# Conditioned two-layer block with latent attention, state-space scan and routed experts

A Trainium2 kernel in Tile, and a series of changes to it. Each change is traced through the code, then its result is given.

The kernel runs attention, a feed-forward layer, a state-space layer and eight routed experts over 256 tokens, and Tile supplies every wait between engines. Most weights are streamed by DMA from `SP`, split into a rounded high part and a remainder by `A.copy` and `V.tensor_sub`, and multiplied in three matmuls that add up in PSUM. In the expert part PSUM is shared out by `psum(ctx, a=4, y=2, t=2)`, and a `Ticks` schedule places the experts' evacuations, transposes and scatters between weight chunks, in part those of the next expert. The last expert's result is added to `x_tok` in four "a" banks called `fin`, from which the normalised rows go to `out`. If an expert has more than 128 tokens, a dynamic loop inside `tc.If(count > P)` serves the rest, and the rows are normalised and written again.

## The inputs

The reference program's inputs, by name, type and shape:

~~~text
x: float32 [1, 256, 1024]
c: float32 [1, 1024]
positions: int32 [1, 256]
ada_w: float32 [2, 1024, 6144]
ada_b: float32 [2, 6144]
norm_g: float32 [2, 2, 1024]
mla_w_in: float32 [1, 1024, 672]
mla_q_norm: float32 [1, 384]
mla_kv_norm: float32 [1, 256]
mla_w_uq: float32 [1, 384, 1536]
mla_w_ukv: float32 [1, 256, 2048]
mla_w_out: float32 [1, 1024, 1024]
ssm_w_in: float32 [1, 1024, 5152]
ssm_conv_w: float32 [1, 4, 3072]
ssm_conv_b: float32 [1, 3072]
ssm_dt_bias: float32 [1, 32]
ssm_a_log: float32 [1, 32]
ssm_d: float32 [1, 32]
ssm_norm: float32 [1, 2048]
ssm_w_out: float32 [1, 2048, 1024]
ffn_w_gate: float32 [1, 1024, 2816]
ffn_w_up: float32 [1, 1024, 2816]
ffn_w_down: float32 [1, 2816, 1024]
moe_w_router: float32 [1, 1024, 8]
moe_w_gate: float32 [1, 8, 1024, 2816]
moe_w_up: float32 [1, 8, 1024, 2816]
moe_w_down: float32 [1, 8, 2816, 1024]
final_norm: float32 [1024]
~~~

## The kernel

This version passes the check below. Parts that the changes do not touch are left out, as marked.

~~~python
import math
from contextlib import ExitStack
import numpy as np
import concourse.bass as bass
import concourse.tile as tile
from concourse import mybir
from concourse.bass import ds
from concourse._compat import with_exitstack
F32 = mybir.dt.float32
F32R = mybir.dt.float32r
I32 = mybir.dt.int32
U32 = mybir.dt.uint32
AF = mybir.ActivationFunctionType
ALU = mybir.AluOpType
AX = mybir.AxisListType
PSUM = bass.MemoryType.PSUM
P = 128
S = 256
D = 1024
DC = D // P
EPS = 1e-6
NH, NOPE, ROPE, VD = 16, 64, 32, 64
QL, KVL = 384, 256
DFF = 2816
DI = 2048
SH, SHD, SG, SN = 32, 64, 4, 128
HPG = SH // SG
NE = 8
ATT_SCALE = (NOPE + ROPE) ** -0.5
NEG = -1.0e30
MAGIC = 12582912.0
C_ID, C_FREQ, C_V, C_U, C_IOTA, C_ROT = 0, 128, 129, 257, 385, 514
NCONST = 642
NMORE = 2
# ... lines 35 to 47 left out
def rows(ap, n, off=0):
    return bass.AP(tensor=ap.tensor, offset=ap.offset + off, ap=[[P, n], [1, P]])
def bcast(ap, n, off=0, parts=P):
    return bass.AP(tensor=ap.tensor, offset=ap.offset + off, ap=[[0, parts], [1, n]])
@with_exitstack
def body(ctx: ExitStack, tc, x, c, positions, ada_w, ada_b, norm_g,
# ... lines 54 to 59 left out
    V, A, PE, G, SP = nc.vector, nc.scalar, nc.tensor, nc.gpsimd, nc.sync
    def mark(name, ap):
        if dbg is not None and name in dbg:
            SP.dma_start(dbg[name], ap)
    per = ctx.enter_context(tc.tile_pool(name="per", bufs=1, side="left"))
    rawp = ctx.enter_context(tc.tile_pool(name="rawp", bufs=8, side="left"))
    hlp = ctx.enter_context(tc.tile_pool(name="hlp", bufs=4, side="left"))
    xctx = ctx.enter_context(ExitStack())
    px = xctx.enter_context(tc.tile_pool(name="px", bufs=1, side="right"))
    dctx = ctx.enter_context(ExitStack())
    pd = dctx.enter_context(tc.tile_pool(name="pd", bufs=1, side="right"))
    nrm = dctx.enter_context(tc.tile_pool(name="nrm", bufs=2, side="right"))
    def scoped(ectx, name, bufs=1, side="right"):
        return ectx.enter_context(tc.tile_pool(name=name, bufs=bufs, side=side, reuse_waits="tile"))
    banks = {}
    def psum(ectx, **tags):
        pool = ectx.enter_context(tc.tile_pool(name="ps" + "_".join(tags), bufs=1, space=PSUM, reuse_waits="tile"))
        banks.clear()
        banks.update({t: (pool, t, n) for t, n in tags.items()})
    def pt(tag):
        pool, tag, n = banks[tag]
        return pool.tile([P, 512], F32, tag=tag, name=tag, bufs=n)
    extra, turn = [], [0]
    def raw(n):
        pool = rawp
        if extra:
            pool = rawp if turn[0] < 8 else extra[0]
            turn[0] = (turn[0] + 1) % (8 + NMORE)
        t = pool.tile([P, 2048], F32, tag="raw", name="raw")
        return t[:, :n]
    def load(ap, k):
        n = ap.shape[1]
        t = raw(k * n).rearrange("p (k n) -> p k n", k=k)
        SP.dma_start(t, ap.rearrange("(k p) n -> p k n", p=P))
        return t
    def load8(ap):
        return [load(ap[h * 512:(h + 1) * 512, :], 4) for h in range(2)]
    def hilo(n):
        hi = hlp.tile([P, 1024], F32R, tag="whi", name="whi")
        lo = hlp.tile([P, 1024], F32R, tag="wlo", name="wlo")
        return hi[:, :n], lo[:, :n]
    def packed(src):
        k, h, n = src.shape[1:]
        t = hlp.tile([P, 1024], F32, tag="whi", name="wcp")[:, :k * h * n]
        A.copy(t.rearrange("p (k h n) -> p k h n", k=k, h=h), src)
        return t.rearrange("p (k m) -> p k m", k=k)
    def split(hi, lo, src):
        A.copy(hi, src)
        V.tensor_sub(lo, src, hi)
    def parts(w):
        k, n = w.shape[1], w.shape[2]
        step = min(k, 1024 // n)
        res = []
        for k0 in range(0, k, step):
            hi, lo = hilo(step * n)
            hi = hi.rearrange("p (k n) -> p k n", k=step)
            lo = lo.rearrange("p (k n) -> p k n", k=step)
            split(hi, lo, w[:, k0:k0 + step, :])
            res += [(hi[:, i, :], lo[:, i, :]) for i in range(step)]
        return res
    def unit8(w, c0, n):
        return parts(w[0][:, :, c0:c0 + n]) + parts(w[1][:, :, c0:c0 + n])
    def cols(ws, sl):
        return [(hi[:, sl], lo[:, sl]) for hi, lo in ws]
    pctx = ctx.enter_context(ExitStack())
    psum(pctx, mm=5, n=2, m=1)
    cT = pd.tile([P, DC], F32, name="cT")
    SP.dma_start(cT, c.rearrange("o (k p) -> p (o k)", p=P))
    cond = pd.tile([P, DC], F32, name="cond")
    A.activation(cond, cT, AF.Silu)
    ones = per.tile([P, P], F32, name="ones")
    g2row = per.tile([P, D], F32, name="g2row")
    V.memset(ones, 1.0)
    eps_t = per.tile([P, 1], F32, name="eps_t")
    V.memset(eps_t, EPS)
    few = per.tile([P, 3], F32, name="few")
    warm, halfpi, zero = few[:, 0:1], few[:, 1:2], few[:, 2:3]
    V.memset(zero, 0.0)
    ej = per.tile([P, 2, S + 2 * NE], F32R, name="ej")
    uones = per.tile([P, 2, P], F32R, name="uones")
    V.memset(halfpi, math.pi / 2)
    cst = per.tile([P, NCONST], F32, name="cst")
    ident = cst[:, C_ID:C_ID + P]
    vecs = pd.tile([P, 3, P], F32, name="vecs")
    vecT = pd.tile([P, 3, P], F32, name="vecT")
    mod = pd.tile([P, 2, 48], F32, name="mod")
    def vec_block(b, n):
        ps = pt("n")
        PE.transpose(ps[:, :n], vecs[:n, b, :], ident[:n, :n])
        V.tensor_copy(vecT[:, b, :n], ps[:, :n])
    def ada_load(i, u):
        return load8(ada_w[i, :, u * 512:(u + 1) * 512])
    def ada_sum(w, acc):
        A.activation(acc, w[0][:, 0, :], AF.Copy, scale=cond[:, 0:1])
        for k in range(1, DC):
            V.scalar_tensor_tensor(acc, w[k // 4][:, k % 4, :], cond[:, k:k + 1], acc, op0=ALU.mult, op1=ALU.add)
    def ada_unit(i, u):
        acc = nrm.tile([P, 512], F32, tag="acc", name="acc")
        ada_sum(ada_load(i, u), acc)
        ps = pt("m")
        for m in range(4):
            PE.transpose(ps[:, m * P:(m + 1) * P], acc[:, m * P:(m + 1) * P], ident)
        dst = mod[:, i, 4 * u:4 * u + 4]
        for m in range(4):
            A.activation(acc[:, m * P:(m + 1) * P], ps[:, m * P:(m + 1) * P], AF.Copy,
                         accum_out=dst[:, m:m + 1])
        V.tensor_add(dst, dst, vecT[:, 0, 48 * i + 4 * u:48 * i + 4 * u + 4])
    def ada_sums(w):
        both = hlp.tile([P, 1024], F32, tag="wlo", name="acc2")
        acc = [both[:, z * 512:(z + 1) * 512] for z in range(2)]
        for k, wk in enumerate(t[:, k, :] for t in w for k in range(t.shape[1])):
            a = acc[k % 2]
            if k < 2:
                V.tensor_scalar(a, wk, cond[:, k:k + 1], None, op0=ALU.mult)
            else:
                V.scalar_tensor_tensor(a, wk, cond[:, k:k + 1], a, op0=ALU.mult, op1=ALU.add)
        return acc
    def ada_pair(u, sums, warm):
        ps = pt("m")
        for i, acc in enumerate(sums):
            keep_warm(warm[i])
            for z in range(2):
                for m in range(4):
                    c = 4 * i + m
                    PE.matmul(ps[:, c:c + 1], acc[z][:, m * P:(m + 1) * P], ones[:, 0:1],
                              start=z == 0 and c == 0, stop=z == 1, skip_group_check=True)
        four = lambda t: t.rearrange("p (i c) -> p i c", c=8)[:, :, 4 * u:4 * u + 4]
        V.tensor_add(four(mod[:, 0, 0:16]), ps[:, 0:8].rearrange("p (i c) -> p i c", c=4), four(vecT[:, 0, 0:16]))
    def keep_warm(n):
        ps = pt("mm") if n else None
        for _ in range(n):
            PE.matmul(ps[:, :P], ones, ones, start=True, stop=True)
    gsc = pd.tile([P, 2, 2, DC], F32, name="gsc")
    def make_gsc(i, t, k0=0, k1=DC):
        sc = mod[:, i, 24 * t + 8 + k0:24 * t + 8 + k1]
        g = vecT[:, 0, 96 + 16 * i + 8 * t + k0:96 + 16 * i + 8 * t + k1]
        V.scalar_tensor_tensor(gsc[:, i, t, k0:k1], sc, 1.0, g, op0=ALU.add, op1=ALU.mult)
    def rstd_cols(ps, src, nch, scale, newton=False):
        acc = nrm.tile([P, S], F32, tag="ss", name="ss")
        A.activation(acc, src(0), AF.Square)
        sqs = [acc]
        for k in range(1, nch):
            sq = nrm.tile([P, S], F32, tag="sq", name="sq")
# ... lines 203 to 213 left out
        rt = nrm.tile([P, 6], F32, tag="r", name="r")
# ... lines 215 to 226 left out
        return r
    def rstd_of(src, nch, scale, newton=False):
        ps = pt("n")
        return spread(ps, rstd_cols(ps, src, nch, scale, newton))
    def spread(ps, r):
        diag = nrm.tile([P, S], F32, tag="ss", name="diag")
        for j in range(2):
            V.tensor_scalar(diag[:, j * P:(j + 1) * P], ident, r[:, j:j + 1], None, op0=ALU.mult)
        PE.matmul(ps[:, :S], ones, diag, start=True, stop=True)
        return ps[:, :S]
    def x_rstd():
        return rstd_of(lambda k: xT[:, k, :], DC, 1.0 / D)
    def normmod(i, t, r=None, ks=range(DC), whole=None):
        r = x_rstd() if r is None else r
        for k in ks:
            g, sh = gsc[:, i, t, k:k + 1], mod[:, i, 24 * t + k:24 * t + k + 1]
            tt = nrm.tile([P, S], F32, tag="tt", name="tt")
            V.scalar_tensor_tensor(tt, xT[:, k, :], g, r, op0=ALU.mult, op1=ALU.mult)
            if whole is not None:
                A.activation(whole[:, k, :], tt, AF.Identity, bias=sh)
                continue
            a = A.activation(hT_hi[:, k, :], tt, AF.Identity, bias=sh)
            v = V.scalar_tensor_tensor(hT_lo[:, k, :], tt, sh, hT_hi[:, k, :], op0=ALU.add, op1=ALU.subtract)
        return None if whole is not None else (a, v)
    def behind(ectx, insts):
        for i in insts:
            ectx.enter_context(tc.issue_after(i.ins))
    def mm3(ps, pairs, first=True, last=True, skip=False):
        n = len(pairs)
        for i, ((whi, wlo), (ahi, alo)) in enumerate(pairs):
            PE.matmul(ps, whi, ahi, start=(first and i == 0), stop=False, skip_group_check=skip)
            PE.matmul(ps, whi, alo, start=False, stop=False, skip_group_check=skip)
            PE.matmul(ps, wlo, ahi, start=False, stop=(last and i == n - 1), skip_group_check=skip)
    def kouter(regions, act):
        n = len(act)
        for k in range(n):
            for ps, first, ws, sl in regions:
                mm3(ps, [((ws[k][0][:, sl], ws[k][1][:, sl]), act[k])], first=first and k == 0,
                    last=k == n - 1, skip=True)
    def halves(ps, ws):
        return [(ps[:, t * S:(t + 1) * S], t == 0, ws, slice(t * 128, (t + 1) * 128)) for t in range(2)]
    def resid(ps, k, i, t):
        V.scalar_tensor_tensor(xT[:, k, :], ps, mod[:, i, 24 * t + 16 + k:24 * t + 17 + k], xT[:, k, :],
                               op0=ALU.mult, op1=ALU.add)
    xT = px.tile([P, DC, S], F32, name="xT")
    wrt = pd.tile([P, DC, NE], F32, name="wrt")
    wrg = pd.tile([P, DC, NE], F32, name="wrg")
    lg0 = pd.tile([P, NE], F32, name="lg0")
    lg = pd.tile([P, 2, NE], F32, name="lg")
    rtok = pd.tile([P, 2], F32, name="rtok")
    with ExitStack() as lctx:
# ... lines 278 to 282 left out
        h32 = mh.tile([P, DC, S], F32, name="h32")
        def win_load(k0, n):
            return load(mla_w_in[0, k0 * P:(k0 + n) * P, :], n)
        SP.dma_start(cst[:, 0:C_V], consts[:, 0:C_V])
# ... lines 287 to 298 left out
        pos_i = mi.tile([P, S], I32, tag="t2", name="pos_i", bufs=2)
# ... lines 300 to 302 left out
        r = nrm.tile([P, 2], F32, tag="r", name="r")
# ... lines 304 to 325 left out
        def win_mm(k, regions):
            for ps, first, sl in regions:
                PE.matmul(ps, win[k // 3][:, k % 3, sl], h32[:, k, :], start=first and k == 0, stop=k == DC - 1,
                          skip_group_check=True)
# ... lines 330 to 336 left out
        ct = mp.tile([P, S], F32, name="ct")
        st = mp.tile([P, S], F32, name="st")
        ang = mi.tile([P, S], F32, tag="t1", name="ang", bufs=2)
        kk = mi.tile([P, S], F32, tag="tr", name="kk", bufs=2)
# ... lines 341 to 358 left out
        qT = mp.tile([98, NH, S], F32, name="qT")
        kT = mp.tile([98, NH, S], F32, name="kT")
# ... lines 361 to 369 left out
        pr = mh.tile([P, 5, S], F32, name="pr")
        def latent(k0, n, g0):
            r = rstd_of(lambda k: pr[:, k0 + k, :], n, 1.0 / (n * P))
            lat = mi.tile([P, n, S], F32, name=f"lat{k0}")
            for k in range(n):
                V.scalar_tensor_tensor(lat[:, k, :], pr[:, k0 + k, :], vecT[:, 2, g0 + k:g0 + k + 1], r,
                                       op0=ALU.mult, op1=ALU.mult)
            return lat
        def rope(src, n):
            tr = mi.tile([P, S], F32, tag="tr", name="tr", bufs=2)[:n]
            t1 = mi.tile([P, S], F32, tag="t1", name="t1", bufs=2)[:n]
            t2 = mi.tile([P, S], F32, tag="t2", name="t2", bufs=2)[:n]
            A.copy(tr, src)
            ps = pt("mm")
            PE.matmul(ps[:n, :S], cst[:n, C_ROT:C_ROT + n], tr, start=True, stop=True)
            V.tensor_mul(t1, tr, ct[:n, :])
            V.tensor_mul(t2, ps[:n, :S], st[:n, :])
            return t1, t2
        def mm32(ps, lhs, rhs, n):
            for k in range(n):
                PE.matmul(ps, lhs(k), rhs(k), start=(k == 0), stop=(k == n - 1))
# ... lines 391 to 404 left out
        v_sb = mp.tile([P, 2, NH * VD], F32, name="v_sb")
# ... lines 406 to 422 left out
        aT_hi = mw.tile([P, DC, S], F32R, name="aT_hi", bufs=1)
        aT_lo = mw.tile([P, DC, S], F32R, name="aT_lo", bufs=1)
# ... lines 425 to 440 left out
        def attend(hp):
            ops = pt("o")
            for h2 in range(2):
# ... lines 444 to 447 left out
                mx = mw.tile([P, 2], F32, tag="mx", name="mx")
# ... lines 449 to 451 left out
                pe = mw.tile([P, 384], F32, tag="pe", name="pe", bufs=3)
                sm = mw.tile([P, 2], F32, tag="sm", name="sm")
# ... lines 454 to 463 left out
                pT = mw.tile([P, 384], F32, tag="pT", name="pT", bufs=3)
# ... lines 465 to 494 left out
    hT_hi = ph.tile([P, DC, S], F32R, name="hT_hi")
    hT_lo = ph.tile([P, DC, S], F32R, name="hT_lo")
    act = [(hT_hi[:, k, :], hT_lo[:, k, :]) for k in range(DC)]
    with ExitStack() as lctx:
# ... lines 499 to 504 left out
        def ffn_gu(s):
# ... lines 506 to 508 left out
            ahi = fw.tile([P, 4, S], F32R, tag="ahi", name="ahi")
            alo = fw.tile([P, 4, S], F32R, tag="alo", name="alo")
            for u in range(n // 256):
# ... lines 512 to 521 left out
                sg = fw.tile([P, 512], F32, tag="sg", name="sg")
# ... lines 523 to 559 left out
    with ExitStack() as lctx:
# ... lines 561 to 568 left out
        hrow = sp1.tile([P, 2, SH], F32, name="hrow")
        SP.dma_start(hrow[:, 0, :], bcast(ssm_dt_bias, SH))
        SP.dma_start(hrow[:, 1, :], bcast(ssm_a_log, SH))
        d_bc = sp1.tile([P, SH], F32, name="d_bc")
        SP.dma_start(d_bc, bcast(ssm_d, SH))
        vec_block(1, 120)
        dcol = sp1.tile([P, 16], F32, name="dcol")
# ... lines 576 to 578 left out
        pick = sp1.tile([SH, SH], F32R, name="pick")
# ... lines 580 to 596 left out
        xr = sp2.tile([SH, S], F32, name="xr")
# ... lines 598 to 601 left out
        dt = sp1.tile([P, 2, SH], F32, name="dt")
        da = sp1.tile([P, 2, SH], F32, name="da")
        xb, e, z, w, q = (sp2.tile([P, 2, SH], F32, name=n) for n in ("xb", "e", "z", "w", "q"))
# ... lines 605 to 621 left out
        cum_hi = sp1.tile([SH, S], F32R, name="cum_hi")
        cum_lo = sp1.tile([SH, S], F32R, name="cum_lo")
        pcum = sp1.tile([P, 2, SH], F32, name="pcum")
        cum = sp2.tile([SH, S], F32, name="cum")
# ... lines 626 to 635 left out
        def unit(w, u, evac, ps=None):
            if ps is None:
                ws = unit8(w, u * 256, 256)
                ps = pt("in")
                kouter(halves(ps, ws), act)
            for t in range(2):
                evac(2 * u + t, ps[:, t * S:(t + 1) * S])
        def conv(dst, ps, ch):
            cw = lambda j: vecT[:, 1, 24 * j + ch:24 * j + ch + 1]
            t = sc_.tile([P, S], F32, tag="cv", name="cv")
            A.activation(t, ps, AF.Identity, bias=vecT[:, 1, 96 + ch:97 + ch], scale=cw(3))
            for j in range(1, 4):
                V.scalar_tensor_tensor(t[:, j:], ps[:, :S - j], cw(3 - j), t[:, j:],
                                       op0=ALU.mult, op1=ALU.add)
            A.activation(dst, t, AF.Silu)
        bT = sp2.tile([P, SG, S], F32, name="bT")
        cmT = sp2.tile([P, SG, S], F32, name="cmT")
# ... lines 653 to 659 left out
        cb0 = sp1.tile([P, SG, S], F32, name="cb0")
        cb1 = sp1.tile([P, SG, P], F32, name="cb1")
# ... lines 662 to 672 left out
        def ssm_xdt(g, xg):
            xdt = sw.tile([P, 2, 512], F32, tag="xdt", name="xdt", bufs=1)
            for j in range(2):
                ps = pt("s")
                for t in range(4):
                    PE.transpose(ps[:, t * P:(t + 1) * P], xg[:, t, j * P:(j + 1) * P], ident)
                V.tensor_tensor(xdt[:, j, :].rearrange("p (h d) -> p h d", h=HPG),
                                ps.rearrange("p (h d) -> p h d", h=HPG),
                                dt[:, j, HPG * g:HPG * g + HPG].unsqueeze(2).to_broadcast([P, HPG, SHD]),
                                ALU.mult)
            return xdt
# ... lines 684 to 696 left out
        def ssm_decay(g, m0, m1):
            A.activation(m0, m0, AF.Exp, scale=-1.0)
            A.activation(m1, m1, AF.Exp, scale=-1.0)
            V.tensor_mul(m0, m0, cb0[:, g, :].unsqueeze(1).to_broadcast([P, HPG, S]))
            V.tensor_mul(m1, m1, cb1[:, g, :].unsqueeze(1).to_broadcast([P, HPG, P]))
# ... lines 702 to 717 left out
        def ssm_norm_of(g, xg, zg):
            r = rstd_of(lambda k: xg[:, k, :], 4, 1.0 / 512, newton=True)
            yhi = sw.tile([P, 4, S], F32R, tag="zg", name="yhi", bufs=3)
            ylo = sw.tile([P, 4, S], F32R, tag="xg", name="ylo", bufs=3)
            for t in range(4):
                gn = vecT[:, 2, 5 + 4 * g + t:6 + 4 * g + t]
                V.scalar_tensor_tensor(xg[:, t, :], xg[:, t, :], gn, r, op0=ALU.mult, op1=ALU.mult)
                split(yhi[:, t, :], ylo[:, t, :], xg[:, t, :])
            return yhi, ylo
        def ssm_out(g, u, yhi, ylo, then=None):
            r0 = g * 512 + u * 256
            ws = parts(load(ssm_w_out[0, r0:r0 + 256, :], 2))
# ... lines 730 to 739 left out
        def last_gate(u):
            acc = nrm.tile([P, 512], F32, tag="acc", name="acc")
            ada_sum(ada_load(1, u), acc)
            sl = slice((u - 10) * 512, (u - 9) * 512)
            ps = pt("m")
            PE.matmul(ps, ones, acc, start=True, stop=True)
            V.tensor_add(g2row[:, sl], ps, g2row[:, sl])
        def decay_tiles():
            return (sw.tile([P, HPG, S], F32, tag="m0", name="m0"), sw.tile([P, HPG, P], F32, tag="m1", name="m1"))
# ... lines 749 to 753 left out
        for g in range(SG):
            xg = sw.tile([P, 4, S], F32, tag="xg", name="xg", bufs=3)
            zg = sw.tile([P, 4, S], F32, tag="zg", name="zg", bufs=3)
# ... lines 757 to 801 left out
        ssq = sp1.tile([P, 2, 2], F32, name="ssq")
        junk = sw.tile([P, 512], F32, tag="m1", name="junk")
        def finish(k0):
            for k in (k0, k0 + 1):
                resid(yps[k // 2][:, (k % 2) * S:(k % 2 + 1) * S], k, 1, 0)
        def logits(k0):
            for k in (k0, k0 + 1):
                for j in range(2):
                    PE.matmul(ps_lg[:, j * NE:(j + 1) * NE], xT[:, k, j * P:(j + 1) * P], wrg[:, k, :],
                              start=False, stop=(k == DC - 1), skip_group_check=True)
        def token_rows(k0):
            q = k0 // 4
            for j in range(2):
                if k0 % 4 == 0:
                    pst[q, j] = pt(("in", "s", "s", "y")[2 * q + j])
                for k in (k0, k0 + 1):
                    PE.transpose(pst[q, j][:, k % 4 * P:(k % 4 + 1) * P], xT[:, k, j * P:(j + 1) * P], ident)
                if k0 % 4 == 2:
                    A.activation(junk, pst[q, j], AF.Square, accum_out=ssq[:, q, j:j + 1])
        def then(m):
            if m == 0:
                early.append(parts(load(moe_w_gate[0, 0, 0:256, 0:1024], 2)))
            if m in (4, 6):
                finish(m - 4)
            if m in (5, 7):
                logits(m - 5)
            if m == 7:
                token_rows(0)
# ... lines 830 to 849 left out
    x_tok = ep.tile([P, 2, D], F32, name="x_tok")
    xt_hi = ep.tile([P, 2, D], F32R, name="xt_hi")
    xt_lo = ep.tile([P, 2, D], F32R, name="xt_lo")
    top = ep.tile([P, 2, 8], F32, name="top")
    tix = ep.tile([P, 2, 8], U32, name="tix")
    wts = ep.tile([P, 2, 4], F32, name="wts")
    m12 = ep.tile([P, 2, 2, NE], F32, name="m12")
    sel = ep.tile([P, 2, NE], F32R, name="sel")
    gates = ep.tile([P, 2, NE], F32, name="gates")
    pos = ep.tile([P, 2, NE], F32, name="pos")
# ... lines 860 to 874 left out
    gain = ep.tile([P, DC], F32, name="gain")
    shift = ep.tile([P, DC], F32, name="shift")
# ... lines 877 to 883 left out
    fn_row = ep.tile([P, D], F32, name="fn_row")
    dctx.close()
    xctx.close()
    ew = scoped(ctx, "moew", 2, "left")
    def slots(dst, posc):
        for j in range(2):
            last = V.tensor_scalar(dst[:, j, :], iota, posc(j), None, op0=ALU.is_equal)
        return last
    def select(e):
        psel = ew.tile([P, 2, 2, P], F32R, tag="psel", name="psel")
        for i in range(2):
            last = slots(psel[:, :, i, :], lambda j: pos[:, j, e + i:e + i + 1])
        return psel, last
# ... lines 897 to 912 left out
    cmx = ep.tile([P, 1], F32, name="cmx")
    cnt_i = ep.tile([P, 1], I32, name="cnt_i")
    ps = pt("y")
    PE.matmul(ps[:, 0:NE], uones[:, 1, :], sel[:, 0, :], start=True, stop=False)
    PE.matmul(ps[:, 0:NE], uones[:, 1, :], sel[:, 1, :], start=False, stop=True)
    V.reduce_max(cmx, ps[:, 0:NE], axis=AX.X)
    V.tensor_copy(cnt_i, cmx)
    sctx.close()
    psum(ctx, a=4, y=2, t=2)
    class Ticks:
        def __init__(self):
            self.now, self.due = 0, {}
        def at(self, t, fn, rank=0):
            self.due.setdefault(t, []).append((rank, fn))
        def tick(self):
            for _, fn in sorted(self.due.pop(self.now, []), key=lambda w: w[0]):
                fn()
            self.now += 1
        def job(self, t, fn, wait=2):
            def start():
                empty = fn()
                self.at(self.now + wait, empty)
            self.at(t, start, 1)
    ticks = Ticks()
    def gathered():
        return (ew.tile([P, DC, P], F32R, tag="xe_hi", name="xe_hi", bufs=3),
                ew.tile([P, DC, P], F32R, tag="xe_lo", name="xe_lo", bufs=3))
    def gather(xs, sel2, cc, bank="t", first=False):
        m = len(xs) * P
        ps = pt(bank)
        for i in range(4):
            j, src = i // 2, (xt_hi, xt_lo)[i % 2]
            PE.matmul(ps[:, :m], src[:, j, cc * P:(cc + 1) * P], sel2[:, j, :, :], start=(i == 0), stop=(i == 3))
        def empty():
            g, sh = gain[:, cc:cc + 1], shift[:, cc:cc + 1]
            tt = ew.tile([P, 2 * P], F32, tag="gt", name="gt")
            if first:
                V.tensor_scalar(tt[:, :m], ps[:, :m], g, sh, op0=ALU.mult, op1=ALU.add)
            else:
                A.activation(tt[:, :m], ps[:, :m], AF.Identity, bias=sh, scale=g)
            for i, (hi, lo) in enumerate(xs):
                split(hi[:, cc, :], lo[:, cc, :], tt[:, i * P:(i + 1) * P])
        return empty
    SL = ((0, 1024), (1024, 1024), (2048, 768))
    class Expert:
        def __init__(self, wg, wu, wd, pe, gcol, xhi, xlo):
            self.wg, self.wu, self.wd, self.pe, self.gcol = wg, wu, wd, pe, gcol
            self.xhi, self.xlo = xhi, xlo
            self.acc, self.at = {}, [{}, {}, {}]
        def prep(self):
            ps = pt("t")
            n = S + 2 * NE
            for j in range(2):
                PE.matmul(ps[:, :n], self.pe[:, j, :], ej[:, j, :], start=(j == 0), stop=(j == 1))
            def empty():
                self.pT = ew.tile([P, S], F32R, tag="peT", name="peT")
                A.copy(self.pT, ps[:, :S])
                self.gs = ew.tile([P, 1], F32, tag="gs", name="gs")
                self.gcol(self.gs, ps[:, S:S + 2 * NE].rearrange("p (z e) -> p z e", z=2))
            return empty
        def stream(self, which, s):
            w = self.wg if which == "g" else self.wu
            c0, n = SL[s]
            acc = [pt("a") for _ in range(2)]
            self.acc[which, s] = acc
            for u in range(4):
                ws = early.pop() if early else parts(load(w[u * 256:u * 256 + 256, c0:c0 + n], 2))
                for k in range(2):
                    kk = 2 * u + k
                    self.acc3(acc, n, self.xhi[:, kk, :], self.xlo[:, kk, :], *ws[k],
                              kk == 0, kk == DC - 1)
                ticks.tick()
        @staticmethod
        def acc3(banks, n, ahi, alo, whi, wlo, first, last):
            for a, w, f, l in ((ahi, whi, first, False), (ahi, wlo, False, False), (alo, whi, False, last)):
                for b in range((n + 511) // 512):
                    m = min(512, n - 512 * b)
                    PE.matmul(banks[b][:, :m], a, w[:, b * 512:b * 512 + m], start=f, stop=l)
        def silu(self, s):
            n = SL[s][1]
            self.sg = ew.tile([P, 1024], F32, tag="sg", name="sg")
            for b, bank in enumerate(self.acc["g", s]):
                m = min(512, n - 512 * b)
                A.activation(self.sg[:, b * 512:b * 512 + m], bank[:, :m], AF.Silu)
        def mul(self, s):
            n = SL[s][1]
            for b, bank in enumerate(self.acc["u", s]):
                m = min(512, n - 512 * b)
                sl = slice(b * 512, b * 512 + m)
                V.tensor_mul(self.sg[:, sl], self.sg[:, sl], bank[:, :m])
        def tr(self, s, q):
            m = min(4, SL[s][1] // P - 4 * q)
            ps = pt("t")
            for i in range(m):
                PE.transpose(ps[:, i * P:(i + 1) * P], self.sg[:, (4 * q + i) * P:(4 * q + i + 1) * P], ident)
            def empty():
                hi = ew.tile([P, 4, P], F32R, tag="at_hi", name="at_hi")
                lo = ew.tile([P, 4, P], F32R, tag="at_lo", name="at_lo")
                split(hi[:, :m, :], lo[:, :m, :], ps[:, :m * P].rearrange("p (k n) -> p k n", k=m))
                self.at[s].update({4 * q + i: (hi[:, i, :], lo[:, i, :]) for i in range(m)})
            return empty
        def down(self, s):
            c0, n = SL[s]
            if s == 0:
                self.y = [pt("y") for _ in range(2)]
            for q in range(0, n // P, 2):
                ws = parts(load(self.wd[c0 + q * P:c0 + (q + 2) * P, :], 2))
                for k in range(2):
                    kk = q + k
                    self.acc3(self.y, D, *self.at[s][kk], *ws[k],
                              c0 + kk == 0, c0 // P + kk == DFF // P - 1)
                ticks.tick()
        def down_half(self, s, nh, q):
            r0 = SL[s][0] + q * P
            sl = slice(nh * 512, (nh + 1) * 512)
            ws = parts(load(self.wd[r0:r0 + 2 * P, sl], 2))
            for k in range(2):
                self.acc3([self.y[nh]], 512, *self.at[s][q + k], *ws[k], False, r0 // P + k == DFF // P - 1)
        def weigh(self, halves=(0, 1)):
            if 0 in halves:
                self.yg = ew.tile([P, D], F32, tag="sg", name="yg")
                self.yhi = ew.tile([P, D], F32R, tag="yhi", name="yhi", bufs=1)
                self.ylo = ew.tile([P, D], F32R, tag="ylo", name="ylo", bufs=1)
            for nh in halves:
                sl = slice(nh * 512, (nh + 1) * 512)
                V.scalar_tensor_tensor(self.yg[:, sl], self.y[nh], self.gs, g2row[:, sl], op0=ALU.mult, op1=ALU.mult)
                split(self.yhi[:, sl], self.ylo[:, sl], self.yg[:, sl])
        def place(self, ps, j, nh, first=True):
            sl = slice(nh * 512, (nh + 1) * 512)
            PE.matmul(ps, self.pT[:, j * P:(j + 1) * P], self.yhi[:, sl], start=first, stop=False)
            PE.matmul(ps, self.pT[:, j * P:(j + 1) * P], self.ylo[:, sl], start=False, stop=True)
        def scatter(self, j, nh):
            ps = pt("t")
            self.place(ps, j, nh)
            part = x_tok[:, j, nh * 512:(nh + 1) * 512]
            return lambda: V.tensor_add(part, ps, part)
        def finish(self):
            self.prep()()
            self.weigh()
            for j in range(2):
                for nh in range(2):
                    self.scatter(j, nh)()
    JN = [(j, nh) for j in range(2) for nh in range(2)]
    xs = gathered(), gathered()
    for cc in range(DC):
        gather(xs, psel, cc, "ttaaaatt"[cc], True)()
    SP.dma_start(fn_row, bcast(final_norm, D))
    prev, nxt = None, {}
    def prepare(e):
        nxt["psel"], _ = select(e)
        nxt["xs"] = gathered(), gathered()
    for e in range(NE):
# ... lines 1065 to 1067 left out
        ex = Expert(moe_w_gate[0, e], moe_w_up[0, e], moe_w_down[0, e], psel[:, :, i, :],
                    lambda dst, src, e=e: V.reduce_sum(dst, src[:, :, e], axis=AX.X),
                    *xs[i])
        if prev is not None:
            for q in range(2):
                ticks.job(t0 + q, lambda q=q, p=prev: p.tr(2, q))
            ticks.job(t0 + 5, prev.prep)
            ticks.at(t0 + 12, prev.weigh)
            for k, (j, nh) in enumerate(JN):
                ticks.job(t0 + 14 + k, lambda j=j, nh=nh, p=prev: p.scatter(j, nh))
        d = 0 if prev is not None else -3
        for s, (ts, tm, tt) in enumerate(((5, 9, 12 + d), (16 + d, 20 + d, 23 + d), (28 + d, 32 + d, 33 + d))):
            ticks.at(t0 + ts, lambda s=s, x=ex: x.silu(s))
            ticks.at(t0 + tm, lambda s=s, x=ex: x.mul(s))
            if s < 2 or last:
                for q in range(2):
                    ticks.job(t0 + tt + q, lambda s=s, q=q, x=ex: x.tr(s, q), 1 if s == 2 else 2)
        if i == 1 and not last:
            ticks.at(t0 + 22, lambda e=e: prepare(e + 1))
            for cc in range(DC):
                ticks.job(t0 + 25 + cc, lambda cc=cc: gather(nxt["xs"], nxt["psel"], cc))
        ex.stream("g", 0)
        ex.stream("u", 0)
        if prev is not None:
            prev.down(2)
        ex.stream("g", 1)
        ex.stream("u", 1)
        ex.down(0)
        ex.stream("g", 2)
        ex.stream("u", 2)
        ex.down(1)
        prev = ex
        bctx.close()
    while ticks.due:
        ticks.tick()
    fin = {}
    sums = ep.tile([P, 2, 2], F32, name="sums")
    rout = ep.tile([P, 2], F32, name="rout")
    def half(nh):
        return slice(nh * 512, (nh + 1) * 512)
    def collect(nh):
        for j in range(2):
            fin[j, nh] = pt("a")
            PE.matmul(fin[j, nh], ident, x_tok[:, j, half(nh)], start=True, stop=False)
    def squares(src, j, nh):
        A.activation(x_sq[:, half(nh)], src, AF.Square, accum_out=sums[:, j, nh:nh + 1])
    def root(j):
        V.tensor_add(rout[:, j:j + 1], sums[:, j, 0:1], sums[:, j, 1:2])
        A.activation(rout[:, j:j + 1], rout[:, j:j + 1], AF.Sqrt, bias=eps_t, scale=1.0 / D)
        V.reciprocal(rout[:, j:j + 1], rout[:, j:j + 1])
    def put(dst, src, j, nh):
        V.scalar_tensor_tensor(dst, src, rout[:, j:j + 1], fn_row[:, half(nh)], op0=ALU.mult, op1=ALU.mult)
        SP.dma_start(out[0, j * P:(j + 1) * P, half(nh)], dst)
    x_sq = ew.tile([P, D], F32, tag="xe_hi", name="x_sq", bufs=3)
    prev.prep()()
    for q in range(0, 6, 2):
        prev.down_half(2, 0, q)
    collect(0)
    for q in range(0, 6, 2):
        prev.down_half(2, 1, q)
        if q == 0:
            prev.weigh((0,))
            A.activation(warm, eps_t, AF.Sqrt)
        if q == 2:
            for j in range(2):
                prev.place(fin[j, 0], j, 0, False)
                squares(fin[j, 0], j, 0)
    prev.weigh((1,))
    collect(1)
    for j in range(2):
        prev.place(fin[j, 1], j, 1, False)
        squares(fin[j, 1], j, 1)
        root(j)
    for j in range(2):
        ot = ew.tile([P, D], F32, tag="sg", name="ot")
        for nh in range(2):
            put(ot[:, half(nh)], fin[j, nh], j, nh)
    for (j, nh), ps in fin.items():
        A.copy(x_tok[:, j, half(nh)], ps)
    count = nc.values_load(cnt_i[0:1, 0:1], min_val=0, max_val=S)
    with tc.If(count > P):
        pos2 = ep.tile([P, 2, NE], F32, name="pos2")
        V.tensor_scalar(pos2, pos, float(P), None, op0=ALU.subtract)
        ecur = ep.tile([P, 1], F32, name="ecur")
        V.memset(ecur, 0.0)
        with tc.For_i(0, NE, 1) as ei:
            pick = ew.tile([P, NE], F32, tag="pick", name="pick")
            pcur = ew.tile([P, 2, NE + 1], F32, tag="pcur", name="pcur")
            V.tensor_scalar(pick, iota8, ecur, None, op0=ALU.is_equal)
            psel = ew.tile([P, 2, 2, P], F32R, tag="psel", name="psel")
            for j in range(2):
                V.tensor_mul(pcur[:, j, :NE], pos2[:, j, :], pick)
                V.reduce_sum(pcur[:, j, NE:NE + 1], pcur[:, j, :NE], axis=AX.X)
            slots(psel[:, :, 0, :], lambda j: pcur[:, j, NE:NE + 1])
            xe = gathered()
            for cc in range(DC):
                gather([xe], psel[:, :, 0:1, :], cc)()
            def gcol(dst, src):
                gm = ew.tile([P, 2, NE], F32, tag="gm", name="gm")
                V.tensor_mul(gm, src, pick.unsqueeze(1).to_broadcast([P, 2, NE]))
                V.reduce_sum(dst, gm, axis=AX.XY)
            ex = Expert(moe_w_gate[0, ds(ei, 1)].rearrange("o k n -> (o k) n"),
                        moe_w_up[0, ds(ei, 1)].rearrange("o k n -> (o k) n"),
                        moe_w_down[0, ds(ei, 1)].rearrange("o k n -> (o k) n"),
                        psel[:, :, 0, :], gcol, *xe)
            for s in range(3):
# ... lines 1174 to 1177 left out
                for q in range(2):
                    ex.tr(s, q)()
                ex.down(s)
            ex.finish()
            V.tensor_scalar(ecur, ecur, 1.0, None, op0=ALU.add)
    with tc.If(count > P):
        for j in range(2):
            x_sq = ew.tile([P, D], F32, tag="xe_hi", name="x_sq", bufs=3)
            for nh in range(2):
                squares(x_tok[:, j, half(nh)], j, nh)
            root(j)
            ot = ew.tile([P, D], F32, tag="sg", name="ot")
            for nh in range(2):
                put(ot[:, half(nh)], x_tok[:, j, half(nh)], j, nh)
_INS = ["x", "c", "positions", "ada_w", "ada_b", "norm_g",
        "mla_w_in", "mla_q_norm", "mla_kv_norm", "mla_w_uq", "mla_w_ukv", "mla_w_out",
        "ssm_w_in", "ssm_conv_w", "ssm_conv_b", "ssm_dt_bias", "ssm_a_log", "ssm_d", "ssm_norm", "ssm_w_out",
        "ffn_w_gate", "ffn_w_up", "ffn_w_down",
        "moe_w_router", "moe_w_gate", "moe_w_up", "moe_w_down", "final_norm"]
def kernel(**inputs):
    import concourse.bacc as bacc
    from concourse.bass_utils import run_bass_kernel_spmd
    nc = bacc.Bacc("TRN2", target_bir_lowering=False, num_devices=1)
    arrays, args = {}, []
    given = [(n, np.ascontiguousarray(inputs[n])) for n in _INS] + [("consts", const_array())]
    for name, a in given:
        arrays[f"in_{name}_dram"] = a
        args.append(nc.dram_tensor(f"in_{name}_dram", a.shape, mybir.dt.from_np(a.dtype),
                                   kind="ExternalInput").ap())
    args.append(nc.dram_tensor("out_0_dram", (1, S, D), F32, kind="ExternalOutput").ap())
    with tile.TileContext(nc) as tc:
        body(tc, *args)
    r = run_bass_kernel_spmd(nc, [arrays], core_ids=[0])
    return r.results[0]["out_0_dram"]
~~~

## The check

Each version is built for the chip and then run in the instruction-level simulator with its race detector on. The run must end, and the outputs must be finite and agree with the reference within bounds. A version can fail by a data race (a PSUM bank conflict among them), a semaphore race, a deadlock, NaN or inf, wrong values, a read of memory that it has not written, or a refusal by the build. The simulator fills memory that was never written with NaN and refuses most reads of bytes that still belong to an earlier tile. Tile gives a tile its slot at its first write; tiles of one tag take their slots in the order in which the code first writes them, while other ready work may be reordered; a deadlock over slots is found when the kernel is built.

## Change 1, to the kernel above

~~~diff
--- before.py
+++ after.py
@@ -1022,30 +1022,20 @@
                     self.acc3(self.y, D, *self.at[s][kk], *ws[k],
                               c0 + kk == 0, c0 // P + kk == DFF // P - 1)
                 ticks.tick()
-        def down_half(self, s, nh, q):
-            r0 = SL[s][0] + q * P
+        def weigh(self):
+            yg = ew.tile([P, D], F32, tag="sg", name="yg")
+            self.yhi = ew.tile([P, D], F32R, tag="yhi", name="yhi", bufs=1)
+            self.ylo = ew.tile([P, D], F32R, tag="ylo", name="ylo", bufs=1)
+            for nh in range(2):
+                sl = slice(nh * 512, (nh + 1) * 512)
+                V.scalar_tensor_tensor(yg[:, sl], self.y[nh], self.gs, g2row[:, sl], op0=ALU.mult, op1=ALU.mult)
+                split(self.yhi[:, sl], self.ylo[:, sl], yg[:, sl])
+        def scatter(self, j, nh):
             sl = slice(nh * 512, (nh + 1) * 512)
-            ws = parts(load(self.wd[r0:r0 + 2 * P, sl], 2))
-            for k in range(2):
-                self.acc3([self.y[nh]], 512, *self.at[s][q + k], *ws[k], False, r0 // P + k == DFF // P - 1)
-        def weigh(self, halves=(0, 1)):
-            if 0 in halves:
-                self.yg = ew.tile([P, D], F32, tag="sg", name="yg")
-                self.yhi = ew.tile([P, D], F32R, tag="yhi", name="yhi", bufs=1)
-                self.ylo = ew.tile([P, D], F32R, tag="ylo", name="ylo", bufs=1)
-            for nh in halves:
-                sl = slice(nh * 512, (nh + 1) * 512)
-                V.scalar_tensor_tensor(self.yg[:, sl], self.y[nh], self.gs, g2row[:, sl], op0=ALU.mult, op1=ALU.mult)
-                split(self.yhi[:, sl], self.ylo[:, sl], self.yg[:, sl])
-        def place(self, ps, j, nh, first=True):
-            sl = slice(nh * 512, (nh + 1) * 512)
-            PE.matmul(ps, self.pT[:, j * P:(j + 1) * P], self.yhi[:, sl], start=first, stop=False)
+            ps = pt("t")
+            PE.matmul(ps, self.pT[:, j * P:(j + 1) * P], self.yhi[:, sl], start=True, stop=False)
             PE.matmul(ps, self.pT[:, j * P:(j + 1) * P], self.ylo[:, sl], start=False, stop=True)
-        def scatter(self, j, nh):
-            ps = pt("t")
-            self.place(ps, j, nh)
-            part = x_tok[:, j, nh * 512:(nh + 1) * 512]
-            return lambda: V.tensor_add(part, ps, part)
+            return lambda: V.tensor_add(x_tok[:, j, sl], ps, x_tok[:, j, sl])
         def finish(self):
             self.prep()()
             self.weigh()
@@ -1100,50 +1090,8 @@
         bctx.close()
     while ticks.due:
         ticks.tick()
-    fin = {}
-    sums = ep.tile([P, 2, 2], F32, name="sums")
-    rout = ep.tile([P, 2], F32, name="rout")
-    def half(nh):
-        return slice(nh * 512, (nh + 1) * 512)
-    def collect(nh):
-        for j in range(2):
-            fin[j, nh] = pt("a")
-            PE.matmul(fin[j, nh], ident, x_tok[:, j, half(nh)], start=True, stop=False)
-    def squares(src, j, nh):
-        A.activation(x_sq[:, half(nh)], src, AF.Square, accum_out=sums[:, j, nh:nh + 1])
-    def root(j):
-        V.tensor_add(rout[:, j:j + 1], sums[:, j, 0:1], sums[:, j, 1:2])
-        A.activation(rout[:, j:j + 1], rout[:, j:j + 1], AF.Sqrt, bias=eps_t, scale=1.0 / D)
-        V.reciprocal(rout[:, j:j + 1], rout[:, j:j + 1])
-    def put(dst, src, j, nh):
-        V.scalar_tensor_tensor(dst, src, rout[:, j:j + 1], fn_row[:, half(nh)], op0=ALU.mult, op1=ALU.mult)
-        SP.dma_start(out[0, j * P:(j + 1) * P, half(nh)], dst)
-    x_sq = ew.tile([P, D], F32, tag="xe_hi", name="x_sq", bufs=3)
-    prev.prep()()
-    for q in range(0, 6, 2):
-        prev.down_half(2, 0, q)
-    collect(0)
-    for q in range(0, 6, 2):
-        prev.down_half(2, 1, q)
-        if q == 0:
-            prev.weigh((0,))
-            A.activation(warm, eps_t, AF.Sqrt)
-        if q == 2:
-            for j in range(2):
-                prev.place(fin[j, 0], j, 0, False)
-                squares(fin[j, 0], j, 0)
-    prev.weigh((1,))
-    collect(1)
-    for j in range(2):
-        prev.place(fin[j, 1], j, 1, False)
-        squares(fin[j, 1], j, 1)
-        root(j)
-    for j in range(2):
-        ot = ew.tile([P, D], F32, tag="sg", name="ot")
-        for nh in range(2):
-            put(ot[:, half(nh)], fin[j, nh], j, nh)
-    for (j, nh), ps in fin.items():
-        A.copy(x_tok[:, j, half(nh)], ps)
+    prev.down(2)
+    prev.finish()
     count = nc.values_load(cnt_i[0:1, 0:1], min_val=0, max_val=S)
     with tc.If(count > P):
         pos2 = ep.tile([P, 2, NE], F32, name="pos2")
@@ -1180,15 +1128,16 @@
                 ex.down(s)
             ex.finish()
             V.tensor_scalar(ecur, ecur, 1.0, None, op0=ALU.add)
-    with tc.If(count > P):
-        for j in range(2):
-            x_sq = ew.tile([P, D], F32, tag="xe_hi", name="x_sq", bufs=3)
-            for nh in range(2):
-                squares(x_tok[:, j, half(nh)], j, nh)
-            root(j)
-            ot = ew.tile([P, D], F32, tag="sg", name="ot")
-            for nh in range(2):
-                put(ot[:, half(nh)], x_tok[:, j, half(nh)], j, nh)
+    mark("x4", x_tok)
+    ssq = ep.tile([P, 2], F32, name="ssq")
+    for j in range(2):
+        ot = ew.tile([P, D], F32, tag="sg", name="ot")
+        A.activation(ot, x_tok[:, j, :], AF.Square, accum_out=ssq[:, j:j + 1])
+        A.activation(ssq[:, j:j + 1], ssq[:, j:j + 1], AF.Sqrt, bias=eps_t, scale=1.0 / D)
+        V.reciprocal(ssq[:, j:j + 1], ssq[:, j:j + 1])
+        V.scalar_tensor_tensor(x_tok[:, j, :], x_tok[:, j, :], ssq[:, j:j + 1], fn_row,
+                               op0=ALU.mult, op1=ALU.mult)
+        SP.dma_start(out[0].rearrange("(j p) d -> p j d", p=P)[:, j, :], x_tok[:, j, :])
 _INS = ["x", "c", "positions", "ada_w", "ada_b", "norm_g",
         "mla_w_in", "mla_q_norm", "mla_kv_norm", "mla_w_uq", "mla_w_ukv", "mla_w_out",
         "ssm_w_in", "ssm_conv_w", "ssm_conv_b", "ssm_dt_bias", "ssm_a_log", "ssm_d", "ssm_norm", "ssm_w_out",
~~~

The change replaces the split tail (`down_half`, `collect`, `place`, `root`, `put`) with `prev.down(2)` and `prev.finish()`, and normalises `x_tok` in one unconditional epilogue after the `If`. Two things are to be checked: whether `prev.at[2]` holds all six entries before `prev.down(2)` reads them, and whether `x_tok` holds every expert's contribution when the epilogue reads it, whichever way the `If` goes.

`SL[2]` is `(2048, 768)`, six chunks of 128. For the last expert `if s < 2 or last:` queues two `tr` jobs at `s == 2`. There `m = min(4, SL[s][1] // P - 4 * q)` gives 4 and then 2, so their `empty` calls write keys 0 to 5 of `self.at[2]`. `while ticks.due:` runs until no job is left, and `prev.down(2)` stands after it, so its three passes of two chunks find every key. `c0 + kk == 0` is false from 2048 up, so the matmuls add to the banks that `down(0)` opened, and the stop falls at 16 + 5 = 21.

Experts 0 to 6 add through the `p.scatter(j, nh)` jobs queued by the following expert, which have all run when that loop ends. Expert 7 adds through the four `scatter` calls of `prev.finish()`. Inside the `If`, which serves only positions shifted by 128, `ex.finish()` adds four parts per trip. All touch the one tile `x_tok`, so Tile orders the `AF.Square` read behind them on either path, and each row of `out` is written once, after its scaling.

Verdict: it passes the check.

Result: the version passed the check.

## Change 2, to the kernel above

~~~diff
--- before.py
+++ after.py
@@ -1142,10 +1142,10 @@
         ot = ew.tile([P, D], F32, tag="sg", name="ot")
         for nh in range(2):
             put(ot[:, half(nh)], fin[j, nh], j, nh)
-    for (j, nh), ps in fin.items():
-        A.copy(x_tok[:, j, half(nh)], ps)
     count = nc.values_load(cnt_i[0:1, 0:1], min_val=0, max_val=S)
     with tc.If(count > P):
+        for (j, nh), ps in fin.items():
+            A.copy(x_tok[:, j, half(nh)], ps)
         pos2 = ep.tile([P, 2, NE], F32, name="pos2")
         V.tensor_scalar(pos2, pos, float(P), None, op0=ALU.subtract)
         ecur = ep.tile([P, 1], F32, name="ecur")
~~~

The change moves the four copies from the `fin` banks into `x_tok` from before `values_load` to the start of the first `If`. Two things are to be checked: whether the four "a" banks keep `fin` until those copies and are released before `pt("a")` reuses them in the loop, and whether nothing needs the updated `x_tok` when `count` is at most `P`.

`psum(ctx, a=4, y=2, t=2)` gives the tag "a" four slots, and the two `collect` calls take all four for `fin`. Nothing overwrites them, so the copies would read the right sums. But the tiles are made outside the `If`, and their last readers are now inside it. Tile schedules an `If` as one unit, and with `count` at most 128 nothing inside runs, so slots of the outer code can be given back only behind the whole block.

The loop lies inside that same block. `ex.tr` reads `self.sg`, which `silu` fills from `self.acc`, and only `stream` fills that, with two `pt("a")`. So the loop needs "a" slots and none of four is free. They come free when the `If` ends, the `If` ends after the loop, and the loop cannot be placed without them: the circle closes.

The second place holds. The later accesses to `x_tok` stand under one of the two `tc.If(count > P)`, and `put` before it used `fin`. The build still finds no order.

Verdict: it deadlocks.

Result: the version deadlocked.

~~~text
DeadlockException: Deadlock detected!
Tile a_14150 (needed by I-14054, BassTileLoopBlock from kernel.py::1153) is waiting for a slot of tag 'a' (without tag= or offset=, a tile's tag is its name) of pool 'psa_y_t' (bufs=4); all of that tag's slots are held by a_13949, a_13951, a_14005, a_14007.
If the tiles on a line above must be live at the same time, raise bufs= for their tag or give some of them another tag.
  line 1208, in kernel: with tile.TileContext(nc) as tc:
~~~

## Change 3, to the kernel above

~~~diff
--- before.py
+++ after.py
@@ -1118,7 +1118,7 @@
     def put(dst, src, j, nh):
         V.scalar_tensor_tensor(dst, src, rout[:, j:j + 1], fn_row[:, half(nh)], op0=ALU.mult, op1=ALU.mult)
         SP.dma_start(out[0, j * P:(j + 1) * P, half(nh)], dst)
-    x_sq = ew.tile([P, D], F32, tag="xe_hi", name="x_sq", bufs=3)
+    x_sq = hlp.tile([P, 1024], F32, tag="whi", name="x_sq")
     prev.prep()()
     for q in range(0, 6, 2):
         prev.down_half(2, 0, q)
@@ -1180,9 +1180,8 @@
                 ex.down(s)
             ex.finish()
             V.tensor_scalar(ecur, ecur, 1.0, None, op0=ALU.add)
-    with tc.If(count > P):
         for j in range(2):
-            x_sq = ew.tile([P, D], F32, tag="xe_hi", name="x_sq", bufs=3)
+            x_sq = hlp.tile([P, 1024], F32, tag="whi", name="x_sq")
             for nh in range(2):
                 squares(x_tok[:, j, half(nh)], j, nh)
             root(j)
~~~

The change takes `x_sq` from the `hlp` tag "whi" instead of the `ew` tag "xe_hi", and moves the second block's normalisation into the first `If`, after the loop. Two things are to be checked: whether the remaining `down_half` calls can get "whi" slots while `x_sq` holds one until its last `squares`, and whether the moved `squares`, `root` and `put` follow every `scatter` into `x_tok`.

The tag "whi" of `hlp` has four slots. Each `down_half` loads two chunks of 512 columns, so `step = min(k, 1024 // n)` is 2 and it takes one "whi" tile. `x_sq` is first written by `squares(fin[j, 0], j, 0)` after the fifth of six `down_half` calls. That write needs `weigh((0,))`, hence `self.y[0]`, complete after the third call; it needs nothing of the sixth. The sixth takes one of the other three slots, whose earlier tiles are read last by `acc3` matmuls that do not wait for `x_sq`. So `self.y[1]` completes, the last `squares` runs, and `x_sq` is released before the `If`.

The moved `for j in range(2):` stands in the body of the `If`, after the `For_i`. All eight trips call `ex.finish()`, whose four `scatter` calls add into `x_tok`. The moved `squares` reads that tile, so Tile places it behind those adds; `root` follows through `sums`, `put` through `rout`, and its writes to `out` behind the earlier ones. With `count` at most 128, the first `put` calls have already written complete rows.

Verdict: it passes the check.

Result: the version passed the check.

## Change 4, to the kernel above

~~~diff
--- before.py
+++ after.py
@@ -79,7 +79,7 @@
     def pt(tag):
         pool, tag, n = banks[tag]
         return pool.tile([P, 512], F32, tag=tag, name=tag, bufs=n)
-    extra, turn = [], [0]
+    extra, turn, halved = [], [0], []
     def raw(n):
         pool = rawp
         if extra:
@@ -104,8 +104,7 @@
         A.copy(t.rearrange("p (k h n) -> p k h n", k=k, h=h), src)
         return t.rearrange("p (k m) -> p k m", k=k)
     def split(hi, lo, src):
-        A.copy(hi, src)
-        V.tensor_sub(lo, src, hi)
+        return A.copy(hi, src), V.tensor_sub(lo, src, hi)
     def parts(w):
         k, n = w.shape[1], w.shape[2]
         step = min(k, 1024 // n)
@@ -114,7 +113,7 @@
             hi, lo = hilo(step * n)
             hi = hi.rearrange("p (k n) -> p k n", k=step)
             lo = lo.rearrange("p (k n) -> p k n", k=step)
-            split(hi, lo, w[:, k0:k0 + step, :])
+            halved[:] = split(hi, lo, w[:, k0:k0 + step, :])
             res += [(hi[:, i, :], lo[:, i, :]) for i in range(step)]
         return res
     def unit8(w, c0, n):
@@ -987,7 +986,8 @@
             for a, w, f, l in ((ahi, whi, first, False), (ahi, wlo, False, False), (alo, whi, False, last)):
                 for b in range((n + 511) // 512):
                     m = min(512, n - 512 * b)
-                    PE.matmul(banks[b][:, :m], a, w[:, b * 512:b * 512 + m], start=f, stop=l)
+                    res = PE.matmul(banks[b][:, :m], a, w[:, b * 512:b * 512 + m], start=f, stop=l)
+            return res
         def silu(self, s):
             n = SL[s][1]
             self.sg = ew.tile([P, 1024], F32, tag="sg", name="sg")
@@ -1027,7 +1027,8 @@
             sl = slice(nh * 512, (nh + 1) * 512)
             ws = parts(load(self.wd[r0:r0 + 2 * P, sl], 2))
             for k in range(2):
-                self.acc3([self.y[nh]], 512, *self.at[s][q + k], *ws[k], False, r0 // P + k == DFF // P - 1)
+                res = self.acc3([self.y[nh]], 512, *self.at[s][q + k], *ws[k], False, r0 // P + k == DFF // P - 1)
+            return res
         def weigh(self, halves=(0, 1)):
             if 0 in halves:
                 self.yg = ew.tile([P, D], F32, tag="sg", name="yg")
@@ -1122,30 +1123,34 @@
     prev.prep()()
     for q in range(0, 6, 2):
         prev.down_half(2, 0, q)
+    for q in range(0, 6, 2):
+        done = prev.down_half(2, 1, q)
+    bctx = ctx.enter_context(ExitStack())
+    behind(bctx, (*halved, done))
+    prev.weigh((0,))
+    A.activation(warm, prev.yhi[:, 0:1], AF.Sqrt, scale=0.0)
     collect(0)
-    for q in range(0, 6, 2):
-        prev.down_half(2, 1, q)
-        if q == 0:
-            prev.weigh((0,))
-            A.activation(warm, eps_t, AF.Sqrt)
-        if q == 2:
-            for j in range(2):
-                prev.place(fin[j, 0], j, 0, False)
-                squares(fin[j, 0], j, 0)
+    for j in range(2):
+        prev.place(fin[j, 0], j, 0, False)
     prev.weigh((1,))
+    ot = [ew.tile([P, D], F32, tag="sg", name="ot") for _ in range(2)]
+    for j in range(2):
+        squares(fin[j, 0], j, 0)
+        V.tensor_mul(ot[j][:, half(0)], fin[j, 0], fn_row[:, half(0)])
     collect(1)
     for j in range(2):
         prev.place(fin[j, 1], j, 1, False)
         squares(fin[j, 1], j, 1)
         root(j)
     for j in range(2):
-        ot = ew.tile([P, D], F32, tag="sg", name="ot")
-        for nh in range(2):
-            put(ot[:, half(nh)], fin[j, nh], j, nh)
-    for (j, nh), ps in fin.items():
-        A.copy(x_tok[:, j, half(nh)], ps)
+        A.activation(ot[j][:, half(0)], ot[j][:, half(0)], AF.Copy, scale=rout[:, j:j + 1])
+        SP.dma_start(out[0, j * P:(j + 1) * P, half(0)], ot[j][:, half(0)])
+        put(ot[j][:, half(1)], fin[j, 1], j, 1)
+    bctx.close()
     count = nc.values_load(cnt_i[0:1, 0:1], min_val=0, max_val=S)
     with tc.If(count > P):
+        for j, nh in JN:
+            prev.scatter(j, nh)()
         pos2 = ep.tile([P, 2, NE], F32, name="pos2")
         V.tensor_scalar(pos2, pos, float(P), None, op0=ALU.subtract)
         ecur = ep.tile([P, 1], F32, name="ecur")
~~~

The change runs all `down_half` calls first, queues the tail behind their last instructions, scales `ot` in two steps, and updates `x_tok` by `prev.scatter` inside the `If`. Two things are to be checked: whether the `issue_after` edges and the two "sg" slots for `yg` and both `ot` tiles admit an order, and whether `prev.pT`, `yhi` and `ylo` stay intact until `prev.scatter` reads them.

`halved` and `done` name the copy, the subtraction and the matmul of the last `down_half`, all traced before `behind`, so the edges point backwards only. "sg" has two slots. `yg` takes one and `ot[0]` the other, once the last `tr` has read `prev.sg`. `ot[1]` takes the slot of `yg` after `prev.weigh((1,))`, which waits for no `ot`. An order exists here.

`prev.scatter` inside the `If` reads `prev.pT`, `prev.yhi` and `prev.ylo`, all made outside it. Tile schedules an `If` as one unit that may be skipped, so these slots can be given back only behind the whole block. "peT" has two slots and leaves one, but "yhi" is made with `bufs=1`.

The loop in that `If` calls `ex.finish()`, and its `weigh` writes a new "yhi". That write needs the only slot, the slot needs the `If` to end, and the `If` cannot end before the loop. "ylo" is in the same state, but `split` writes `hi` first, so "yhi" is met first. The build finds no order.

Verdict: it deadlocks.

Result: the version deadlocked.

~~~text
DeadlockException: Deadlock detected!
Tile yhi_15025 (needed by I-14068, BassTileLoopBlock from kernel.py::1158) is waiting for a slot of tag 'yhi' (without tag= or offset=, a tile's tag is its name) of pool 'moew' (bufs=1); all of that tag's slots are held by yhi_13986.
If the tiles on a line above must be live at the same time, raise bufs= for their tag or give some of them another tag.
  line 1213, in kernel: with tile.TileContext(nc) as tc:
~~~
